# A change to a kernel

A Trainium2 kernel in raw Bass. Each change is traced through the code before it is run; then its result is given, and at the end why.

## The inputs

From the reference program:

~~~python
D_MODEL = 2048
BATCH = 1
SEQ = 512
DEPTH = 1
CHUNK = 64
EPS = 1e-6
SSM_WIDTH = D_MODEL // 4
SSM_GROUP = 16
SSM_GROUPS = SSM_WIDTH // SSM_GROUP
SSM_STATE = 64
MLSTM_WIDTH = D_MODEL - SSM_WIDTH
MLSTM_HEADS = 4
MLSTM_HEAD_DIM = MLSTM_WIDTH // MLSTM_HEADS
CONV_WIDTH = 4
PEER_HEADS = 8
PEER_QUERY_DIM = 256
PEER_NKEYS = 128
PEER_TOPK = 16
PEER_EXPERTS = PEER_NKEYS * PEER_NKEYS
PEER_TOKEN_BLOCK = 128
IN_SPLITS = (SSM_WIDTH, MLSTM_WIDTH, MLSTM_WIDTH, MLSTM_HEADS, MLSTM_HEADS, D_MODEL, D_MODEL)
IN_WIDTH = sum(IN_SPLITS)
IN_OFFSETS = tuple(int(o) for o in np.cumsum(IN_SPLITS)[:-1])
kernel_name = 'hybrid_s5_mlstm_peer_block'
~~~

The reference program's inputs, by name, type and shape:

~~~text
x: float32 [1, 512, 2048]
norm1_g: float32 [1, 2048]
w_in: float32 [1, 2048, 7688]
lam_re: float32 [1, 32, 64]
lam_im: float32 [1, 32, 64]
log_dt: float32 [1, 32]
b_re: float32 [1, 32, 64, 16]
b_im: float32 [1, 32, 64, 16]
c_re: float32 [1, 32, 16, 64]
c_im: float32 [1, 32, 16, 64]
d_skip: float32 [1, 512]
w_glu: float32 [1, 512, 4096]
conv_w: float32 [1, 4, 1536]
conv_b: float32 [1, 1536]
w_q: float32 [1, 4, 384, 384]
w_k: float32 [1, 4, 384, 384]
w_v: float32 [1, 4, 384, 384]
b_i: float32 [1, 4]
b_f: float32 [1, 4]
mh_gain: float32 [1, 1536]
mlstm_skip: float32 [1, 1536]
w_mlstm_out: float32 [1, 1536, 2048]
w_out: float32 [1, 2048, 2048]
norm2_g: float32 [1, 2048]
w_query: float32 [1, 2048, 2048]
key1: float32 [1, 8, 128, 128]
key2: float32 [1, 8, 128, 128]
expert_u: float32 [1, 16384, 2048]
expert_v: float32 [1, 16384, 2048]
norm_f_g: float32 [2048]
~~~

## The kernel

This version passes the check below. Parts that the changes do not touch are left out, as marked.

~~~python
from contextlib import ExitStack
import numpy as np
import concourse.bass as bass
from concourse import mybir
ALU = mybir.AluOpType
ACT = mybir.ActivationFunctionType
AX_X = mybir.AxisListType.X
F32 = mybir.dt.float32
F32R = mybir.dt.float32r
I32 = mybir.dt.int32
U32 = mybir.dt.uint32
P = 128
T = 512
D = 2048
KC = D // P
# ... lines 16 to 18 left out
STATE, GROUP, GROUPS = 64, 16, 32
PH, NKEY, TOPK = 8, 128, 16
EPS = 1e-6
UNIT = 2048
# ... lines 23 to 35 stand in the diff
EARLY = GROUPS_E
U_PAIR = U_DOWN + 4 * (EARLY - 1)
N_STREAM = U_PAIR + 8 * (GROUPS_E - EARLY) + 4
GROUPS_D = GROUPS_E // 2
# ... lines 40 to 45 stand in the diff
LOG2E, LN2_HI, LN2_LO = 1.4426950408889634, 0.693359375, -2.12194440e-4
ROUND = 12582912.0
# ... lines 48 to 50 left out
def build(nc, a, out_d):
    ctx = ExitStack()
    with ctx:
        base = (nc.sbuf_base + 63) // 64 * 64
        room = nc.sbuf_usable_end - base
        def S(name, shape, dt, kb):
            size = 4 * int(np.prod(shape[1:]))
            assert kb * 1024 + size <= room, (name, kb * 1024 + size, room)
            return nc.alloc_sbuf_tensor_at(name, shape, dt, offset=base + int(kb * 1024))
        def sem(name):
            return ctx.enter_context(nc.semaphore(name))
# ... lines 62 to 65 left out
        ones = S("ones", [P, P], F32, 202.75)
        ones_r = S("ones_r", [P, P], F32R, 203.25)
        ident = S("ident", [P, P], F32, 203.75)
# ... lines 69 to 74 stand in the diff
        xt = S("xt", [P, 2, T], F32, 184)
        sqf = S("sqf", [P, 2, T], F32, 192)
        sq_sum = S("sq_sum", [P, T], F32, 200)
# ... lines 78 to 146 left out
        h2 = S("h2", [P, KC, T], F32, 48)
        t_hi = S("t_hi", [P, KC, T], F32R, 96)
        t_lo = S("t_lo", [P, KC, T], F32R, 128)
# ... lines 150 to 168 left out
        slot = S("slot", [P, 3, TB, PH, TOPK], F32, 176)
        sgl = S("sgl", [P, 2, T], F32, 192)
# ... lines 171 to 190 stand in the diff
        hg = S("hg", [P, KC - FIN_V, T], F32, 148)
# ... lines 192 to 194 left out
        mm = [bank("mm0"), bank("mm1")]
        sb_ = [bank("sc0"), bank("sc1")]
        dn, st = bank("dn"), bank("st")
        pv = [bank("pv0"), bank("pv1")]
        heads_out = [pv[0], pv[1], st]
        qkv_bank = [mm[0], mm[1], sb_[0], sb_[1], mm[0], mm[1], mm[0], mm[1], mm[0], mm[1]]
        bank_parts = [b[:].rearrange("p (t a j) -> p t a j", t=2, a=2) for b in (pv[0], pv[1], sb_[0], sb_[1])]
# ... lines 202 to 207 stand in the diff
        xm_d = nc.dram_tensor("xm_d", (MC, 2, P, T), F32R).ap()
        xc_d = nc.dram_tensor("xc_d", (MC, 2, P, T), F32R).ap()
# ... lines 210 to 219 stand in the diff
        proj_done, proj_free = sem("proj_done"), sem("proj_free")
        vec_in, x_in = sem("vec_in"), [sem(f"x_in{i}") for i in range(4)]
        wif_in, craw_in = sem("wif_in"), sem("craw_in")
        const_done = sem("const_done")
        sq_done, qsum_done, ssq_done, rt_done = sem("sq_done"), sem("qsum_done"), sem("ssq_done"), sem("rt_done")
# ... lines 225 to 228 left out
        small_done, chunk_done = sem("small_done"), sem("chunk_done")
# ... lines 230 to 250 left out
        qp_done, qhi_done, qlo_done = sem("qp_done"), sem("qhi_done"), sem("qlo_done")
# ... lines 252 to 254 left out
        tr_done, trc_done = sem("tr_done"), sem("trc_done")
# ... lines 256 to 258 left out
        up_out, up_in = [sem("up_out0"), sem("up_out1")], [sem("up_in0"), sem("up_in1")]
# ... lines 260 to 271 stand in the diff
        dve_step, pool_step = sem("dve_step"), sem("pool_step")
# ... lines 273 to 277 left out
        def _(sp):
            for i in range(4):
                sp.dma_start(x[:, 4 * i:4 * i + 4, :], a["xT"][:, 4 * i:4 * i + 4, :]).then_inc(x_in[i], 16)
                if i == 0:
                    sp.dma_start(raw[:, 0, :], a["stream"][0]).then_inc(raw_in[0], 16)
            sp.dma_start(raw[:, 1, :], a["stream"][1]).then_inc(raw_in[1], 16)
            with sp.Fori(1, U_DOWN // 2) as m:
                for k in range(2):
                    sp.wait_ge(hi_done, 2 * m + k - 1)
                    sp.wait_ge(lo_done, 2 * m + k - 1)
                    sp.dma_start(raw[:, k, :], a["stream"][2 * m + k]).then_inc(raw_in[k], 16)
            gg_src = g_d.rearrange("n i (g j) t -> g i n (j t)", j=8)
            def load_down(g, v):
                sp.wait_ge(hi_done, U_DOWN + 8 * g + v - 1)
                sp.wait_ge(lo_done, U_DOWN + 8 * g + v - 1)
                sp.dma_start(raw[:, v % 2, :], a["stream"][U_DOWN + 8 * g + 4 * (v % 2) + v // 2])\
                    .then_inc(raw_in[v % 2], 16)
            for g in range(GROUPS_D - 1):
                for v in range(8):
# ... lines 297 to 301 left out
                    if v == 0:
                        sp.wait_ge(proj_done, O_UP + N_UP)
                        if g:
                            sp.wait_ge(gated_done, 8 * g)
# ... lines 306 to 312 stand in the diff
                sp.wait_ge(done, n)
                sp.dma_start(out_d[:, c0:c1, :], fin[:, c0:c1, :]).then_inc(fin_out, 16)
# ... lines 315 to 320 left out
            sp.wait_ge(fin_out, 16 * 6)
        @block.gpsimd
        def _(pool):
            n = [0]
            def step(ins):
                n[0] += 1
                ins.then_inc(pool_step, 1)
                pool.wait_ge(pool_step, n[0])
# ... lines 329 to 461 left out
            pool.wait_ge(hflo_done, MC)
# ... lines 463 to 481 stand in the diff
                pool.tensor_tensor(wlo[:, nk, :], raw[:, nk, :], whi[:, nk, :].bitcast(F32), ALU.subtract)\
                    .then_inc(lo_done, 1)
            pool.wait_ge(proj_free, O_UP)
            pool.dma_start(h2_d, h2[:]).then_inc(h2_copied, 16)
            pool.wait_ge(khi_done, 1)
            pool.wait_ge(lo_done, U_HEAD + 4)
            pool.tensor_tensor(key_lo, key_raw[:], key_hi.bitcast(F32), ALU.subtract).then_inc(klo_done, 1)
            def indices(hd):
                for r in range(2):
                    pool.wait_ge(eq_done, 2 * hd + r + 1)
                    for tb in range(TB):
                        e = eqs[r][:, tb * TOPK:(tb + 1) * TOPK, :]
                        last = pool.tensor_tensor(
                            e, e, i12[:, r, tb, :].unsqueeze(1).to_broadcast([P, TOPK, TOPK]), ALU.mult)
# ... lines 496 to 552 stand in the diff
                pool.tensor_tensor(fin[:, d, :], hg[:, d - FIN_V, :], rs[:], ALU.mult).then_inc(finp_done, 1)
        @block.scalar
        def _(act):
            def met():
                act.wait_ge(const_done, 4)
            def split_hi(m, k, free=None):
# ... lines 559 to 561 left out
                act.activation(whi[:, k, :], raw[:, k, :], ACT.Copy).then_inc(hi_done, 1)
            def next_hi(m, k, free):
                nm, nk = (m, 1) if k == 0 else (m + 1, 0)
                split_hi(nm, nk, free)
# ... lines 566 to 568 left out
            act.wait_ge(const_done, 4)
# ... lines 570 to 680 left out
            def head(h):
# ... lines 682 to 686 left out
                def weights(s):
                    act.wait_ge(en_done, 4 * h + s + 1)
                    act.activation(ex[:, s % 2, 0:T - P * s], ex[:, s % 2, 0:T - P * s], ACT.Exp).then_inc(ex_done, 1)
# ... lines 690 to 769 left out
            def norm_high(d):
# ... lines 771 to 774 left out
                else:
                    act.wait_ge(qp_done, 2)
                act.activation(t_hi[:, d, :], xt[:, d % 2, :], ACT.Copy).then_inc(ahi_done, 1)
            def first_query(k):
                act.wait_ge(qs_done, k + 1)
                act.activation(qq_hi[:, k, :], tq[:, k, :], ACT.Copy).then_inc(qhi_done, 1)
# ... lines 781 to 785 left out
            next_hi(U_HEAD // 2 + 1, 0, (qp_done, 2))
            for d in range(12, KC):
# ... lines 788 to 822 stand in the diff
                queries(hd)
                softmax_exp(hd - 1)
                ups(hd)
# ... lines 826 to 832 stand in the diff
                    for v in range(3):
# ... lines 834 to 839 stand in the diff
                    act.wait_ge(gst_out[s2], 16 * r2)
                    for s in range(4):
                        m, n = U_HOT // 2 + 2 * block_no + s // 2, 4 * block_no + s
                        next_hi(m, s % 2, (proj_done, O_UP + N_HOT + n))
                        for b in range(4):
                            act.wait_ge(hot_used, 8 + 4 * n + b + 1)
                            act.activation(gst[:, s2, :, 8 * s + 2 * b:8 * s + 2 * b + 2],
# ... lines 847 to 853 stand in the diff
                act.wait_ge(gated_done, n + 1)
                act.activation(actb[:, par, 0, v, :], gl[:, v % 2, :], ACT.Copy).then_inc(acthi_done, 1)
            with act.Fori(0, (U_DOWN - 8 - U_PLAIN) // 4) as r:
                for s in range(4):
# ... lines 858 to 870 stand in the diff
                else:
                    act.wait_ge(v_done, 16 * g + 2 * v)
                split_hi((U_DOWN + v + 1) // 2 + 4 * g, (v + 1) % 2)
            act.wait_ge(proj_done, O_UP + N_UP)
# ... lines 875 to 881 left out
            def squares(chunks):
                for d in chunks:
                    act.wait_ge(qsum_done, KC + 1 + d)
                    act.wait_ge(acct_free, d // 4 + 1)
                    act.wait_ge(v_free, 8 + 16 * (GROUPS_D - 1) + d + 1)
                    act.activation(sqf[:, d % 2, :], h2[:, d, :], ACT.Square).then_inc(sq_done, 1)
# ... lines 888 to 905 left out
        def _(dve):
            n = [0]
            def step(ins):
                n[0] += 1
                ins.then_inc(dve_step, 1)
                dve.wait_ge(dve_step, n[0])
# ... lines 912 to 927 left out
            def next_lo(m, k):
                nm, nk = (m, 1) if k == 0 else (m + 1, 0)
                split_lo(nm, nk)
# ... lines 931 to 1047 left out
            for i in range(1, 9):
                c0, s0 = ptab[:, 0, i - 1, :], ptab[:, 1, i - 1, :]
# ... lines 1050 to 1054 left out
            def conv(n, k):
# ... lines 1056 to 1060 left out
                for lag in (1, 2, 3):
                    ins = dve.scalar_tensor_tensor(o[:, lag:T], i[:, 0:T - lag], tap[3 - lag], o[:, lag:T],
# ... lines 1063 to 1161 left out
            with dve.Fori(0, SC) as c:
# ... lines 1163 to 1168 left out
                for k in range(4):
# ... lines 1170 to 1176 left out
                    for lv in range(5, 9):
# ... lines 1178 to 1183 left out
                        ins = dve.scalar_tensor_tensor(ts_[:, w:2 * w], tc_[:, 0:w], psin, dtmp[:, 1, 0:w],
# ... lines 1185 to 1252 left out
            def qkv(h, j):
                dve.wait_ge(qkv_hi_done, 10 * h + j + 1)
                src = qkv_bank[j]
                if j < 3:
                    ins = dve.tensor_tensor(q_lo[:, j, :], src[:], q_hi[:, j, :].bitcast(F32), ALU.subtract)
                elif j < 6:
                    ins = dve.scalar_tensor_tensor(k_lo[:, j - 3, :], src[:], HD ** -0.5,
                                                   k_hi[:, j - 3, :].bitcast(F32), ALU.mult, ALU.subtract)
                else:
                    ins = dve.tensor_tensor(v_lo[:, j - 6, :], src[:, 0:HD], v_hi[:, j - 6, :].bitcast(F32),
# ... lines 1263 to 1473 left out
            def gates(one, hd):
# ... lines 1475 to 1479 left out
                for r in range(2):
                    dve.wait_ge(eqm_done, 2 * hd + r + 1)
                    dve.tensor_reduce(slot[:, 1 + r, :, hd, :], eqs[r].rearrange("p (b k) a -> p b k a", b=TB),
                                      AX_X, ALU.add).then_inc(slot_done, 1)
# ... lines 1484 to 1493 left out
            gates(one, PH - 1)
            dve.wait_ge(trc_done, 3)
            dve.tensor_tensor(gate_lo[:, 0:TD], dn[:, 0:TD], gate_hi[:, 0:TD].bitcast(F32), ALU.subtract)\
# ... lines 1497 to 1513 stand in the diff
            iota_b = iota[:].unsqueeze(1).to_broadcast([P, 8, P])
            dve.wait_ge(h2_copied, 16)
            lo_cols = gate_lo[:].rearrange("p (n w) -> p n w", w=8)
            def hot_rows(n8, b):
                dve.wait_ge(hot_used, 4 * n8 + 4)
                dve.tensor_tensor(hot_j[:, b, :, :], iota_b, j_cols[:, n8, :].unsqueeze(2).to_broadcast([P, 8, P]),
                                  ALU.is_equal).then_inc(hotj_done, 1)
# ... lines 1521 to 1529 stand in the diff
                for b in range(4):
                    dve.wait_ge(gcopy_done, 4 * n8 + b + 1)
# ... lines 1532 to 1553 stand in the diff
                                  ALU.mult).then_inc(gated_done, 1)
            def act_low(par, v, n):
                dve.wait_ge(acthi_done, n + 1)
                dve.tensor_tensor(actb[:, par, 1, v, :], gl[:, v % 2, :], actb[:, par, 0, v, :].bitcast(F32),
                                  ALU.subtract).then_inc(actlo_done, 1)
            def down_lo(g, v):
                split_lo((U_DOWN + v + 1) // 2 + 4 * g, (v + 1) % 2)
            def add_down(g, q):
                for b in range(4):
                    dve.wait_ge(v_done, 16 * g + 4 * q + b + 1)
# ... lines 1564 to 1586 stand in the diff
                        dve.wait_ge(gn_in, 16 * g + 16)
                    dve.wait_ge(upn_in[v % 2], 64 * g + 16 * (v // 2) + 16)
# ... lines 1589 to 1591 left out
                        add_down(g, v // 2)
# ... lines 1593 to 1609 stand in the diff
            def add_gathered():
# ... lines 1611 to 1614 left out
            last = BATCH * (GROUPS_D - 2)
            for v in range(8):
# ... lines 1617 to 1624 stand in the diff
                    add_gathered()
                if v % 2 == 1:
                    add_down(GROUPS_D - 1, v // 2)
            dve.wait_ge(v_free, 8 + 16 * GROUPS_D)
            norm_scale(2, pv[0])
            dve.sem_inc(small_done, 1)
# ... lines 1631 to 1635 left out
        def _(pe):
            def mm3(out, lh, ll, rh, rl, start, stop):
                pe.matmul(out, lh, rh, start=start, stop=False)
                pe.matmul(out, lh, rl, start=False, stop=False)
                return pe.matmul(out, ll, rh, start=False, stop=stop)
            def w(k, c0, width=P):
                return whi[:, k, c0:c0 + width], wlo[:, k, c0:c0 + width]
            def proj(m, k, o, rh, rl, kc=KC, b=None, c0=0, wait=True):
                if wait:
                    pe.wait_ge(lo_done, 2 * m + k + 1)
                pe.wait_ge(proj_free, o - 1)
                out = mm[k if b is None else b][:]
                for d in range(kc):
                    last = mm3(out, *w(k, c0 + P * d), rh[:, d, :], rl[:, d, :], d == 0, d == kc - 1)
                last.then_inc(proj_done, 1)
# ... lines 1651 to 1845 left out
            pe.wait_ge(lo_done, U_WO + 1)
            pe.wait_ge(proj_free, O_WO - 1)
# ... lines 1848 to 1856 left out
            proj(U_HEAD // 2 - 1, 0, O_UP - 2, mg_hi, mg_lo)
            pe.wait_ge(lo_done, U_HEAD)
            pe.wait_ge(proj_free, O_UP - 2)
# ... lines 1860 to 1867 stand in the diff
                    if first and k == 0:
# ... lines 1869 to 1874 left out
                last.then_inc(qp_done, 1)
            def key_scores(hd):
                for k in range(2):
                    pe.wait_ge(qlo_done, 2 * hd + k + 1)
                    pe.wait_ge(sco_free, 4 * hd)
                    for tb in range(TB):
                        ts_, c = slice(P * tb, P * tb + P), 2 * NKEY * (tb % 2)
                        bank_ = key_bank[k][tb // 2]
                        pe.matmul(bank_[:, c:c + 2 * NKEY].rearrange("p (a j) -> p a j", a=2), qq_hi[:, k, ts_],
                                  key_both[:, :, hd, k, :], start=True, stop=False)
                        last = pe.matmul(bank_[:, c:c + NKEY], qq_lo[:, k, ts_], key_hi[:, hd, k, :],
# ... lines 1886 to 1912 stand in the diff
                    pe.wait_ge(qlo_done, 2 * PH)
                    for v in range(3):
                        for tb in range(TB - 1):
# ... lines 1916 to 1922 stand in the diff
                    m, k, n = U_HOT // 2 + 2 * r + s // 2, s % 2, 4 * r + s
# ... lines 1924 to 1930 stand in the diff
                                if v % 2 == 0:
                                    pe.wait_ge(gps_free, 4 * n + v // 2 + 1)
                                one = pe.matmul(vo[v // 2][:, 2 * P * (v % 2):2 * P * (v % 2) + 2 * P], hot_i[:, k, v, :],
                                                hot_jg[:, k, v, :, :].rearrange("p a j -> p (a j)"), start=True, stop=True)
                                if v % 2 == 1:
                                    one.then_inc(hot_used, 1)
# ... lines 1937 to 1943 stand in the diff
                if v < 2:
# ... lines 1945 to 1955 left out
            pe.wait_ge(gps_free, 4 + 16 * BLOCKS)
            pe.wait_ge(glo_done, 1)
            pe.sem_inc(v_free, 8)
            with pe.Fori(0, GROUPS_D - 1) as g:
                for v in range(8):
                    if v == 2:
                        pe.wait_ge(proj_free, O_UP + N_UP)
                    down(g, v)
            for v in range(8):
                if v == 2:
                    pe.wait_ge(acc_done, SLOTS)
                    for b in range(4):
                        pe.wait_ge(v_free, 8 + 16 * (GROUPS_D - 1) + b + 1)
# ... lines 1969 to 1973 left out
                    pe.wait_ge(acct_free, 4)
# ... lines 1975 to 1981 stand in the diff
            last.then_inc(ssq_done, 1)
# ... lines 1983 to 1985 left out
def _stream(i):
# ... lines 1987 to 1994 left out
    for h in range(HEADS):
# ... lines 1996 to 1998 left out
        b[:, 0:3 * HD], b[:, 3 * HD:5 * HD] = k.reshape(P, -1), v[:, 1:3].reshape(P, -1)
    s[U_YB:U_WO, :, 0:ML_W] = _blocks(i["w_mlstm_out"][0])
# ... lines 2001 to 2009 stand in the diff
# ... lines 2010 to 2031 left out
def _s5_tables(i):
    b_tab = np.zeros((SC + 1, P, 2, P), np.float32)
    c_tab = np.zeros((P, 2, 16, 32), np.float32)
    for g in range(GROUPS):
        c, k, half = g // 8, g // 2 % 4, g % 2
        ch, st = 32 * k + GROUP * half, STATE * half
# ... lines 2038 to 2041 left out
def kernel(**inputs):
# ... lines 2043 to 2051 left out
    keys = np.stack([i["key1"][0], i["key2"][0]], 1)
    arrays = {
# ... lines 2054 to 2059 stand in the diff
    out = nc.dram_tensor("out", (P, KC, T), F32, kind="ExternalOutput").ap()
# ... lines 2061 to 2064 left out
~~~

## The check

Each version is built for the chip and then run in the instruction-level simulator with its race detector on. The run must end, and the outputs must be finite and agree with the reference within bounds. A version can fail by a data race, a semaphore race, a deadlock, NaN or inf, wrong values, a read of memory that it has not written, or a refusal by the build. The simulator fills memory that was never written with NaN and refuses most reads of bytes that still belong to an earlier tile. The race detector takes semaphore waits and drains, with what follows from them, as order. Queue order serves between TensorE's matmuls and transposes, except in the row-tile case below; on another engine it does not order a compute instruction's write after an earlier compute instruction's read, whatever the distance. It also counts as data races, when nothing orders them, two engines on one PSUM bank and 32-partition quadrant, reads included; two matmuls from different row tiles of one tiling mode into one bank and quadrant; and two Pool instructions in which different Q7 cores both read or both write the same 16 partitions, the cores being counted from each operand's start partition. A wait on an engine's compute instruction covers its earlier compute instructions. Most reads of SBUF or PSUM bytes last written under another tensor's name are refused, padding included.

## Change 1, to the kernel above

~~~diff
--- before.py
+++ after.py
@@ -23,13 +23,14 @@
 U_SSM, U_XM, U_Z, U_GA, U_GB = 0, 4, 16, 28, 44
 U_GLU, U_QKV, U_YB, U_WO = 60, 68, 76, 92
 U_HEAD = 108
-U_FILL = U_HEAD + 6 * PH
+HEAD_UPS = 2
+U_FILL = U_HEAD + (2 + HEAD_UPS) * PH
 U_HOT = U_FILL + 4
 GROUPS_E = 32
 TD = T - P
 BLOCKS = TD // 32
 N_UP = 4 * GROUPS_E
-N_FILL, N_HOT = 4 * PH, 4 * PH + 4
+N_FILL, N_HOT = HEAD_UPS * PH, HEAD_UPS * PH + 4
 N_PLAIN = N_HOT + 4 * BLOCKS
 U_PLAIN = U_HOT + 4 * BLOCKS
 U_DOWN = U_FILL + N_UP - N_FILL
@@ -40,6 +41,8 @@
 SLOTS = PH * TOPK
 FIN_V = 11
 BATCH = 9
+HOT_DOTS = 4 * BLOCKS
+DOT_TILES = 50
 O_GLU, O_QKV, O_YB, O_WO, O_UP = 60, 92, 132, 148, 164
 V_G1, V_G2, V_GF, V_DSKIP, V_CW, V_CB, V_GAIN, V_SKIP = 0, 16, 32, 48, 52, 100, 112, 124
 V_LRE, V_LIM, V_LDT, V_BI, V_BF, N_VEC = 136, 152, 168, 184, 185, 186
@@ -69,6 +72,7 @@
         tri = S("tri", [P, P], F32, 204.25)
         iota = S("iota", [P, P], F32, 204.75)
         rs = S("rs", [P, T], F32, 205.25)
+        ident_r = S("ident_r", [P, P], F32R, 201)
         sq = S("sq", [P, 2, T], F32, 176)
         ms = S("ms", [P, T], F32, 180)
         nt = S("nt", [P, T], F32, 182)
@@ -171,20 +175,20 @@
         slot_t = S("slot_t", [P, 2, T], F32, 82)
         gate_hi = S("gate_hi", [P, T], F32R, 80)
         gate_lo = S("gate_lo", [P, T], F32, 86)
-        hot_i = S("hot_i", [P, 2, 8, P], F32R, 48)
-        hot_j = S("hot_j", [P, 2, 8, P], F32, 56)
+        hot_i = S("hot_i", [P, 2, 8, T], F32R, 96)[:, :, :, TD:T]
+        hot_j = S("hot_j", [P, 2, 8, T], F32R, 128)[:, :, :, TD:T]
         hot_jg = S("hot_jg", [P, 2, 8, 2, P], F32R, 64)
         gst = S("gst", [P, 2, P, 32], F32, 160)
         gl = S("gl", [P, 2, TD], F32, 196)
         gg = S("gg", [P, 2, 6144], F32, 80)[:, :, 0:BLOCKS * 256].rearrange("p r (n w) -> p r n w", w=256)
         actb = S("actb", [P, 2, 11264], F32R, 116)[:, :, 0:16 * TD].rearrange("p r (a j t) -> p r a j t", a=2, t=TD)
-        idx_f = S("idx_f", [P, 4, SLOTS], F32, 88)
-        tok = S("tok", [P, 1], F32, 90)
-        idx_v = S("idx_v", [P, 4, SLOTS], U32, 92)
-        idx_e = S("idx_e", [P, SLOTS], U32, 94)
-        gate3 = S("gate3", [P, SLOTS], F32, 94.5)
-        el = S("el", [P, SLOTS], F32, 95)
-        ac = S("ac", [P, SLOTS], F32, 95.5)
+        t_tok = S("t_tok", [P, D], F32, 88)
+        gu = [S(f"gu{i}", [P, D], F32, kb) for i, kb in enumerate((48, 56, 160, 168, 176, 184))]
+        idx = S("idx", [P, SLOTS], U32, 199)
+        gate3 = S("gate3", [P, SLOTS], F32, 199.5)
+        dots = S("dots", [P, SLOTS], F32, 200)
+        ac = S("ac", [P, SLOTS], F32, 200.5)
+        sq_fin = S("sq_fin", [P, T], F32, 92)
         acc = S("acc", [P, D], F32, 96)
         gv = [S(f"gv{i}", [P, D], F32, kb) for i, kb in enumerate((140, 148, 184))]
         sql = S("sql", [P, 4, T], F32, 140)
@@ -202,6 +206,7 @@
         vo = [pv[0], pv[1], sb_[0], sb_[1]]
         vo2 = [vo, [mm[0], mm[1], dn, st]]
         key_bank = [[sb_[0], sb_[1]], [dn, st]]
+        tt_bank = [sb_[0], sb_[1], st, sb_[0]]
         hsq = (hs[:, 0, :], hs[:, 1, :], hs2[:])
         eqs = (eq[:], cand[:].rearrange("p b k a -> p (b k) a"))
         spill = nc.dram_tensor("spill", (44, P, T), F32).ap()
@@ -210,10 +215,9 @@
         u_d = nc.dram_tensor("u_d", (SC, 2, P, T), F32R).ap()
         uf_d = nc.dram_tensor("uf_d", (SC, P, T), F32).ap()
         ya_d = nc.dram_tensor("ya_d", (KC, P, T), F32).ap()
-        ev_d = nc.dram_tensor("ev_d", (NKEY * NKEY, D), F32).ap()
         gates_d = nc.dram_tensor("gates_d", (3, HEADS, T), F32).ap()
         h2_d = nc.dram_tensor("h2_d", (P, KC, T), F32).ap()
-        up_d = nc.dram_tensor("up_d", (N_UP, P, T), F32).ap()
+        up_d = nc.dram_tensor("up_d", (N_UP, P, TD), F32).ap()
         g_d = nc.dram_tensor("g_d", (BLOCKS, P, P, 32), F32).ap()
         raw_in = [sem("raw_in0"), sem("raw_in1")]
         hi_done, lo_done = sem("hi_done"), sem("lo_done")
@@ -260,12 +264,13 @@
         h2_copied, g_in = sem("h2_copied"), sem("g_in")
         gated_done, acthi_done, actlo_done = sem("gated_done"), sem("acthi_done"), sem("actlo_done")
         v_done, v_free, half_done = sem("v_done"), sem("v_free"), sem("half_done")
-        el_in, ac_done, acc_done = sem("el_in"), sem("ac_done"), sem("acc_done")
-        gv_in = [sem(f"gv_in{i}") for i in range(3)]
+        row_in = [sem(f"row_in{i}") for i in range(4)]
+        dot_done, ac_done, acc_done = sem("dot_done"), sem("ac_done"), sem("acc_done")
+        plain_fills = (SLOTS - HOT_DOTS) // 4
+        row_fills = [plain_fills + HOT_DOTS // 2, plain_fills + HOT_DOTS // 2, plain_fills]
         acct_done, acct_free = sem("acct_done"), sem("acct_free")
         qc_done, qs_done = sem("qc_done"), sem("qs_done")
         gn_in, upn_in = sem("gn_in"), [sem("upn_in0"), sem("upn_in1")]
-        ev_out = sem("ev_out")
         fin_done, fin_out = sem("fin_done"), sem("fin_out")
         finp_done, hg_done = sem("finp_done"), sem("hg_done")
         sql_done = sem("sql_done")
@@ -306,7 +311,7 @@
                         sp.dma_start(gg[:, (g + 1) % 2, :, :], gg_src[g + 1]).then_inc(gn_in, 16)
                     sp.wait_ge(actlo_done, 8 * g + v + 7)
                     sp.wait_ge(up_out[v % 2], 64 * g + 16 * (v // 2) + 80)
-                    sp.dma_start(gl[:, v % 2, :], up_d[8 * g + 8 + v, :, 0:TD]).then_inc(upn_in[v % 2], 16)
+                    sp.dma_start(gl[:, v % 2, :], up_d[8 * g + 8 + v]).then_inc(upn_in[v % 2], 16)
             for v in range(8):
                 load_down(GROUPS_D - 1, v)
             def store(done, c0, c1, n):
@@ -463,19 +468,19 @@
             pool.dma_start(key_raw[:], a["keys"]).then_inc(key_in, 16)
             for b in range(2):
                 pool.dma_start(xres[:, b, :], a["xT"][:, b, :]).then_inc(xr_in[b], 16)
-            def add_square(r, d, buf, b):
+            def add_square(r, d, total, buf, b):
                 pool.wait_ge(qsum_done, (KC + 1) * r + d + 1)
                 pool.wait_ge(sq_done, KC * (r + 1) + d + 1)
-                pool.tensor_tensor(sq_sum[:], sq_sum[:], buf[:, b, :], ALU.add).then_inc(qsum_done, 1)
+                pool.tensor_tensor(total[:], total[:], buf[:, b, :], ALU.add).then_inc(qsum_done, 1)
             pool.wait_ge(pv_free, MC)
             pool.memset(sq_sum[:], 0.0).then_inc(qsum_done, 1)
             with pool.Fori(0, KC // 2 - 1) as p:
                 for b in range(2):
-                    add_square(0, 2 * p + b, sq, b)
+                    add_square(0, 2 * p + b, sq_sum, sq, b)
                     pool.wait_ge(proj_free, O_WO + 2 * p + b + 1)
                     pool.dma_start(xres[:, b, :], a["xT"][:, 2 * p + b + 2, :]).then_inc(xr_in[b], 16)
             for b in range(2):
-                add_square(0, KC - 2 + b, sq, b)
+                add_square(0, KC - 2 + b, sq_sum, sq, b)
             def next_lo(m, k):
                 nm, nk = (m, 1) if k == 0 else (m + 1, 0)
                 pool.wait_ge(hi_done, 2 * nm + nk + 1)
@@ -496,57 +501,61 @@
                     last.then_inc(eqm_done, 1)
             def head_lo(hd, units):
                 for n in units:
-                    next_lo(U_HEAD // 2 + 3 * hd + n // 2, n % 2)
-            head_lo(0, range(3, 6))
+                    next_lo(U_HEAD // 2 + 2 * hd + n // 2, n % 2)
+            head_lo(0, (3,))
             with pool.Fori(1, PH) as hd:
                 head_lo(hd, (0, 1))
                 indices(hd - 1)
-                head_lo(hd, (2, 3, 4, 5))
+                head_lo(hd, (2, 3))
             next_lo(U_FILL // 2, 0)
             indices(PH - 1)
             for jj in (1, 2, 3):
                 next_lo((U_FILL + jj) // 2, jj % 2)
+            def row_dots(s):
+                b = s % 2 if s < HOT_DOTS else 2 + (s - HOT_DOTS) % 4
+                pool.indirect_dma_start(gu[b][:], None, a["eu"],
+                                        bass.IndirectOffsetOnAxis(ap=idx[:, s:s + 1], axis=0))\
+                    .then_inc(row_in[b if b < 2 else b - 2], 16)
+            pool.wait_ge(small_done, 2)
+            pool.wait_ge(trc_done, 7)
+            row_dots(0)
+            row_dots(1)
+            for s in range(HOT_DOTS):
+                next_lo((U_HOT + s) // 2, s % 2)
+                if s < HOT_DOTS - 2:
+                    pool.wait_ge(dot_done, s + 1)
+                    row_dots(s + 2)
             pool.wait_ge(hot_used, 8 + 16 * BLOCKS)
-            pool.dma_start(h2[:], h2_d).then_inc(h2_copied, 16)
             for b in range(2):
                 pool.wait_ge(gst_out[b], 16 * (BLOCKS // 2))
+            for s in range(HOT_DOTS, SLOTS):
+                if s >= HOT_DOTS + 4:
+                    pool.wait_ge(dot_done, s - 3)
+                row_dots(s)
+            pool.dma_start(h2[:], h2_d).then_inc(h2_copied, 16)
+            pool.wait_ge(dot_done, SLOTS)
             gg_src = g_d.rearrange("n i (g j) t -> g i n (j t)", j=8)
             pool.dma_start(gg[:, 0, :, :], gg_src[0]).then_inc(g_in, 16)
             def load_up(n, k):
                 pool.wait_ge(up_out[k], 16 * (n // 2) + 16)
-                pool.dma_start(gl[:, k, :], up_d[n, :, 0:TD]).then_inc(up_in[k], 16)
+                pool.dma_start(gl[:, k, :], up_d[n]).then_inc(up_in[k], 16)
             for v in range(8):
                 if v >= 2:
                     pool.wait_ge(actlo_done, v - 1)
                 load_up(v, v % 2)
             pool.wait_ge(proj_done, O_UP + N_UP)
-            pool.wait_ge(small_done, 2)
-            pool.wait_ge(ev_out, 16 * N_UP)
-            ups_flat = up_d.rearrange("n p (t o) -> (n p t) o", o=1)
-            def activations(b):
-                for s in range(BATCH * b, min(BATCH * (b + 1), SLOTS)):
-                    pool.indirect_dma_start(el[:, s:s + 1], None, ups_flat,
-                                            bass.IndirectOffsetOnAxis(ap=idx_e[:, s:s + 1], axis=0)).then_inc(el_in, 16)
             def rows(s):
                 if s >= 3:
                     pool.wait_ge(acc_done, s - 2)
-                pool.indirect_dma_start(gv[s % 3][:], None, ev_d,
-                                        bass.IndirectOffsetOnAxis(ap=idx_v[:, 0, s:s + 1], axis=0))\
-                    .then_inc(gv_in[s % 3], 16)
-            for s in range(3):
-                rows(s)
-            for k in range(2):
-                pool.wait_ge(up_out[k], 16 * (N_UP // 2))
-            activations(0)
-            for s in range(3, SLOTS):
-                if s % BATCH == 3:
-                    pool.wait_ge(ac_done, s // BATCH + 1)
-                    activations(s // BATCH + 1)
+                pool.indirect_dma_start(gv[s % 3][:], None, a["ev"],
+                                        bass.IndirectOffsetOnAxis(ap=idx[:, s:s + 1], axis=0))\
+                    .then_inc(row_in[s % 3], 16)
+            for s in range(SLOTS):
                 rows(s)
             pool.wait_ge(gated_done, N_UP)
-            pool.memset(sq_sum[:], 0.0).then_inc(qsum_done, 1)
+            pool.memset(sq_fin[:], 0.0).then_inc(qsum_done, 1)
             for d in range(KC - 4):
-                add_square(1, d, sqf, d % 2)
+                add_square(1, d, sq_fin, sqf, d % 2)
             pool.wait_ge(small_done, 3)
             for d in range(FIN_V, KC):
                 pool.wait_ge(hg_done, d - FIN_V + 1)
@@ -788,35 +797,30 @@
                 norm_high(d)
             for k in range(2):
                 first_query(k)
-            ev_dst = ev_d.rearrange("(g i j) (q c) -> g q i j c", i=P, j=4, q=4)
-            def gather_rows(g, q):
-                act.dma_start(ev_dst[g, q], a["stream"][U_DOWN + 4 * g + q].rearrange("i (j c) -> i j c", j=4))\
-                    .then_inc(ev_out, 16)
             def stored_up(half, k):
                 n = 2 * half + k
                 act.wait_ge(proj_done, O_UP + n + 1)
                 act.wait_ge(up_out[k], 16 * half)
-                act.activation(sgl[:, k, :], mm[k][:], ACT.Gelu_apprx_tanh).then_inc(proj_free, 1)
+                act.activation(sgl[:, k, 0:TD], mm[k][:, 0:TD], ACT.Gelu_apprx_tanh).then_inc(proj_free, 1)
                 act.wait_ge(proj_free, O_UP + n + 1)
-                act.dma_start(up_d[n], sgl[:, k, :]).then_inc(up_out[k], 16)
+                act.dma_start(up_d[n], sgl[:, k, 0:TD]).then_inc(up_out[k], 16)
             def queries(hd):
-                m = U_HEAD // 2 + 3 * hd
-                for k in range(2):
-                    next_hi(m, k, (proj_done, O_UP + 4 * hd) if k == 0 else (qp_done, 2 * hd + 1))
+                m = U_HEAD // 2 + 2 * hd
+                for k in range(2):
+                    next_hi(m, k, (proj_done, O_UP + 2 * hd) if k == 0 else (qp_done, 2 * hd + 1))
                     act.wait_ge(qp_done, 2 * hd + k + 1)
                     act.wait_ge(sco_done, 2 * hd)
                     act.activation(qq_hi[:, k, :], pv[k][:], ACT.Copy).then_inc(qhi_done, 1)
             def ups(hd, first=False):
-                m = U_HEAD // 2 + 3 * hd
-                for jj in range(4):
+                m = U_HEAD // 2 + 2 * hd
+                for jj in range(HEAD_UPS):
                     if jj or not first:
-                        next_hi(m + 1 + jj // 2, jj % 2,
-                                (qp_done, 2 * hd + 2) if jj == 0 else (proj_done, O_UP + 4 * hd + jj))
-                    stored_up(2 * hd + jj // 2, jj % 2)
-                    gather_rows(hd, jj)
+                        next_hi(m + 1, jj, (qp_done, 2 * hd + 2) if jj == 0 else (proj_done, O_UP + 2 * hd + 1))
+                    stored_up(hd, jj)
             def softmax_exp(hd):
                 act.wait_ge(gsub_done, hd + 1)
                 act.activation(ge[:], ge[:], ACT.Exp).then_inc(gexp_done, 1)
+            act.activation(ident_r[:], ident[:], ACT.Copy).then_inc(const_done, 1)
             act.wait_ge(klo_done, 1)
             ups(0, first=True)
             with act.Fori(1, PH) as hd:
@@ -826,7 +830,6 @@
             for jj in range(4):
                 next_hi((U_FILL + jj) // 2, jj % 2, (proj_done, O_UP + N_FILL + jj))
                 stored_up((N_FILL + jj) // 2, jj % 2)
-                gather_rows(PH, jj)
                 if jj == 1:
                     softmax_exp(PH - 1)
                 if jj == 2:
@@ -834,6 +837,12 @@
                         act.wait_ge(tr_done, v + 1)
                         act.activation(gate_hi[:, 0:TD] if v == 0 else slot_t[:, v - 1, 0:TD],
                                        (dn, pv[0], pv[1])[v][:, 0:TD], ACT.Copy).then_inc(trc_done, 1)
+                    for q in range(3):
+                        act.wait_ge(tr_done, 3 + q + 1)
+                        act.activation(t_tok[:, T * q:T * q + T], tt_bank[q][:], ACT.Copy).then_inc(trc_done, 1)
+                if jj == 3:
+                    act.wait_ge(tr_done, 7)
+                    act.activation(t_tok[:, 3 * T:D], tt_bank[3][:], ACT.Copy).then_inc(trc_done, 1)
             with act.Fori(0, BLOCKS // 2) as r2:
                 for s2 in range(2):
                     block_no = 2 * r2 + s2
@@ -847,7 +856,6 @@
                                            bank_parts[b][:, :, 0, :].rearrange("p t j -> p j t"), ACT.Copy)\
                                 .then_inc(gcopy_done, 1)
                         stored_up(N_HOT // 2 + 2 * block_no + s // 2, s % 2)
-                        gather_rows(N_HOT // 4 + block_no, s)
                     act.wait_ge(gps_free, 4 + 16 * block_no + 16)
                     act.dma_start(g_d[block_no], gst[:, s2, :, :]).then_inc(gst_out[s2], 16)
             def act_high(par, v, n):
@@ -858,13 +866,14 @@
                     m, k = U_PLAIN // 2 + 2 * r + s // 2, s % 2
                     next_hi(m, k, (proj_done, O_UP + N_FILL - U_FILL + 2 * m + k))
                     stored_up(m - (U_FILL - N_FILL) // 2, k)
-                    gather_rows(N_PLAIN // 4 + r, s)
             for v in range(8):
                 m, k = U_DOWN // 2 - 4 + v // 2, v % 2
                 next_hi(m, k, (proj_done, O_UP + N_FILL - U_FILL + 2 * m + k))
                 stored_up(m - (U_FILL - N_FILL) // 2, k)
-                gather_rows(GROUPS_E - 2 + v // 4, v % 4)
                 act_high(1, v, v)
+                if v == 1:
+                    act.wait_ge(dot_done, SLOTS)
+                    act.activation(dots[:], dots[:], ACT.Gelu_apprx_tanh).then_inc(ac_done, 1)
             def down_hi(g, v):
                 if v % 2 == 1:
                     act.wait_ge(half_done, 4 * g + v // 2 + 1)
@@ -1497,17 +1506,7 @@
                 .then_inc(glo_done, 1)
             dve.wait_ge(slot_done, 2 * PH)
             gate_g, i_g, j_g = (slot[:, v, TB - 1, :, :].rearrange("p h k -> p (h k)") for v in range(3))
-            step(dve.tensor_tensor(idx_f[:, 0, :], iota[:], ident[:], ALU.mult))
-            step(dve.tensor_reduce(tok[:], idx_f[:, 0, :], AX_X, ALU.add))
-            step(dve.tensor_scalar(tok[:], tok[:], float(TD), None, ALU.add))
-            step(dve.scalar_tensor_tensor(idx_f[:, 0, :], j_g, float(NKEY), i_g, ALU.mult, ALU.add))
-            dve.scalar_tensor_tensor(idx_e[:], idx_f[:, 0, :], float(T), tok[:].to_broadcast([P, SLOTS]),
-                                     ALU.mult, ALU.add)
-            step(dve.tensor_scalar(idx_f[:, 1, :], j_g, 1.5, 0.25, ALU.subtract, ALU.mult))
-            step(dve.tensor_scalar(idx_f[:, 1, :], idx_f[:, 1, :], ROUND, None, ALU.add))
-            step(dve.tensor_scalar(idx_f[:, 1, :], idx_f[:, 1, :], -ROUND, None, ALU.add))
-            step(dve.scalar_tensor_tensor(idx_f[:, 2, :], idx_f[:, 1, :], 508.0, j_g, ALU.mult, ALU.add))
-            dve.scalar_tensor_tensor(idx_v[:, 0, :], i_g, 4.0, idx_f[:, 2, :], ALU.mult, ALU.add)
+            dve.scalar_tensor_tensor(idx[:], i_g, float(NKEY), j_g, ALU.mult, ALU.add)
             dve.tensor_copy(gate3[:], gate_g).then_inc(small_done, 1)
             i_cols, j_cols = (slot_t[:, v, :].rearrange("p (n w) -> p n w", w=8) for v in range(2))
             g_cols = gate_hi[:].bitcast(F32).rearrange("p (n w) -> p n w", w=8)
@@ -1521,9 +1520,9 @@
                 dve.tensor_tensor(hot_i[:, b, :, :], iota_b, i_cols[:, n8, :].unsqueeze(2).to_broadcast([P, 8, P]),
                                   ALU.is_equal)
                 dve.wait_ge(hotj_done, n8 + 1)
-                dve.tensor_tensor(hot_jg[:, b, :, 0, :], hot_j[:, b, :, :],
+                dve.tensor_tensor(hot_jg[:, b, :, 0, :], hot_j[:, b, :, :].bitcast(F32),
                                   g_cols[:, n8, :].unsqueeze(2).to_broadcast([P, 8, P]), ALU.mult)
-                dve.tensor_tensor(hot_jg[:, b, :, 1, :], hot_j[:, b, :, :],
+                dve.tensor_tensor(hot_jg[:, b, :, 1, :], hot_j[:, b, :, :].bitcast(F32),
                                   lo_cols[:, n8, :].unsqueeze(2).to_broadcast([P, 8, P]), ALU.mult)\
                     .then_inc(hot_done, 1)
             def gather(n8, s2, s):
@@ -1532,22 +1531,25 @@
                     part = gst[:, s2, :, 8 * s + 2 * b:8 * s + 2 * b + 2]
                     dve.tensor_tensor(part, part, bank_parts[b][:, :, 1, :].rearrange("p t j -> p j t"), ALU.add)\
                         .then_inc(gps_free, 1)
+            def dot(s):
+                if s < HOT_DOTS:
+                    b, filled, fill = s % 2, row_in[s % 2], s // 2 + 1
+                else:
+                    q = (s - HOT_DOTS) % 4
+                    b, filled, fill = 2 + q, row_in[q], (s - HOT_DOTS) // 4 + 1 + (HOT_DOTS // 2 if q < 2 else 0)
+                dve.wait_ge(filled, 16 * fill)
+                dve.tensor_tensor_reduce(gu[b][:], gu[b][:], t_tok[:], 1.0, 0.0, ALU.mult, ALU.add,
+                                         dot_cols[:, s, :]).then_inc(dot_done, 1)
+            dot_cols = dots[:].rearrange("p (s o) -> p s o", o=1)
             dve.sem_inc(gps_free, 4)
             dve.wait_ge(glo_done, 1)
-            dve.wait_ge(lo_done, U_HOT + 1)
+            dve.wait_ge(trc_done, 7)
             hot_rows(0, 0)
-            with dve.Fori(0, BLOCKS // 2 - 1) as r:
-                for i in range(8):
-                    m = U_HOT // 2 + 4 * r + i // 2
-                    next_lo(m, i % 2)
-                    hot_rows(8 * r + i + 1, (i + 1) % 2)
-                    gather(8 * r + i, i // 4, i % 4)
-            for i in range(8):
-                r = BLOCKS // 2 - 1
-                next_lo(U_HOT // 2 + 4 * r + i // 2, i % 2)
-                if i < 7:
-                    hot_rows(8 * r + i + 1, (i + 1) % 2)
-                gather(8 * r + i, i // 4, i % 4)
+            for at in range(HOT_DOTS):
+                if at < HOT_DOTS - 1:
+                    hot_rows(at + 1, (at + 1) % 2)
+                gather(at, at // 4 % 2, at % 4)
+                dot(at)
             def gate(par, v, n):
                 g3 = gl[:, v % 2, :].rearrange("p (n t) -> p n t", n=BLOCKS)
                 dve.tensor_tensor(g3, g3, gg[:, par, :, :].rearrange("p n (j t) -> p n j t", j=8)[:, :, v, :],
@@ -1564,23 +1566,17 @@
                     dve.tensor_tensor(h2[:, 4 * q + b, 0:TD], h2[:, 4 * q + b, 0:TD], vo2[q % 2][b][:, 0:TD],
                                       ALU.add).then_inc(v_free, 1)
             def weigh(s, b, fill, first=False):
-                dve.wait_ge(gv_in[b], 16 * fill)
+                dve.wait_ge(row_in[b], 16 * row_fills[b] + 16 * fill)
                 if first:
                     dve.tensor_scalar(acc[:], gv[b][:], ac[:, 0:1], None, ALU.mult).then_inc(acc_done, 1)
                 else:
                     dve.wait_ge(acc_done, s)
                     dve.scalar_tensor_tensor(acc[:], gv[b][:], ac_cols[:, s, :], acc[:], ALU.mult, ALU.add)\
                         .then_inc(acc_done, 1)
-            def weights(s0, n, upto):
-                dve.wait_ge(el_in, 16 * upto)
-                dve.tensor_tensor(ac[:, bass.ds(s0, n)], el[:, bass.ds(s0, n)], gate3[:, bass.ds(s0, n)], ALU.mult)\
-                    .then_inc(ac_done, 1)
             ac_cols = ac[:].rearrange("p (s o) -> p s o", o=1)
             def down_group(g, slots, peeled=False):
                 if slots:
                     dve.wait_ge(gn_in, 16 * g + 16)
-                    weights(BATCH * (g - 1), BATCH, BATCH * g)
-                    dve.wait_ge(ac_done, g)
                 for v in range(8):
                     down_lo(g, v)
                     if v == 0 and not slots:
@@ -1593,17 +1589,25 @@
                     if slots:
                         for c in (range(2) if v == 0 else range(v + 1, v + 2)):
                             weigh(BATCH * (g - 1) + c, c % 3, 3 * (g - 1) + c // 3 + 1, peeled and c == 0)
-            with dve.Fori(U_PLAIN // 2, U_DOWN // 2 - 4) as m:
-                for k in range(2):
-                    next_lo(m, k)
+            dve.wait_ge(lo_done, U_PLAIN + 1)
+            s = HOT_DOTS
+            for at in range(U_DOWN - 8 - U_PLAIN):
+                next_lo((U_PLAIN + at) // 2, at % 2)
+                while s < min(SLOTS, HOT_DOTS + (SLOTS - HOT_DOTS) * (at + 1) // DOT_TILES):
+                    dot(s)
+                    s += 1
+            assert s == SLOTS
             dve.wait_ge(g_in, 16)
             for v in range(8):
                 next_lo(U_DOWN // 2 - 4 + v // 2, v % 2)
                 dve.wait_ge(up_in[v % 2], 16 * (v // 2) + 16)
                 gate(0, v, v)
                 act_low(1, v, v)
+            dve.wait_ge(ac_done, 1)
+            dve.tensor_tensor(ac[:], dots[:], gate3[:], ALU.mult).then_inc(ac_done, 1)
             dve.wait_ge(h2_copied, 32)
             down_group(0, False)
+            dve.wait_ge(ac_done, 2)
             down_group(1, True, peeled=True)
             with dve.Fori(2, GROUPS_D - 1) as g:
                 down_group(g, True)
@@ -1617,8 +1621,6 @@
                 if v < 7:
                     down_lo(GROUPS_D - 1, v)
                 if v == 0:
-                    weights(last, SLOTS - last, SLOTS)
-                    dve.wait_ge(ac_done, GROUPS_D - 1)
                     for s in range(last, SLOTS):
                         weigh(s, s % 3, s // 3 + 1)
                 if v == 2:
@@ -1860,8 +1862,16 @@
             for d in range(KC - 1):
                 output_chunk(1, d).then_inc(u3_done, 1)
             output_chunk(1, KC - 1).then_inc(proj_done, 1)
+            def up_chunk(k, d):
+                return mm3(mm[k][:, 0:TD], *w(k, P * d), t_hi[:, d, 0:TD], t_lo[:, d, 0:TD], d == 0, d == KC - 1)
+            def up_tile(m, k, n):
+                pe.wait_ge(lo_done, 2 * m + k + 1)
+                pe.wait_ge(proj_free, O_UP + n - 1)
+                for d in range(KC):
+                    last = up_chunk(k, d)
+                last.then_inc(proj_done, 1)
             def query(hd, k, first=False):
-                pe.wait_ge(lo_done, U_HEAD + 6 * hd + k + 1)
+                pe.wait_ge(lo_done, U_HEAD + 4 * hd + k + 1)
                 if not first:
                     pe.wait_ge(qlo_done, 2 * hd)
                 for d in range(KC):
@@ -1886,27 +1896,30 @@
                                          start=False, stop=True)
                     last.then_inc(sco_done, 1)
             def head_up(hd, jj):
-                proj(U_HEAD // 2 + 3 * hd + 1 + jj // 2, jj % 2, O_UP + 4 * hd + jj, t_hi, t_lo)
+                up_tile(U_HEAD // 2 + 2 * hd + 1, jj, 2 * hd + jj)
             query(0, 0, first=True)
             query(0, 1, first=True)
             pe.wait_ge(lo_done, U_HEAD + 3)
             pe.wait_ge(proj_free, O_UP - 1)
             for d in range(KC):
                 pe.wait_ge(alo_done[d % 2], KC + KC // 2 + d // 2 + 1)
-                last = mm3(mm[0][:], *w(0, P * d), t_hi[:, d, :], t_lo[:, d, :], d == 0, d == KC - 1)
+                last = up_chunk(0, d)
             last.then_inc(proj_done, 1)
             head_up(0, 1)
             pe.wait_ge(klo_done, 1)
             key_scores(0)
-            for jj in (2, 3):
-                head_up(0, jj)
             with pe.Fori(1, PH) as hd:
                 for k in range(2):
                     query(hd, k)
                 head_up(hd, 0)
                 key_scores(hd)
-                for jj in (1, 2, 3):
-                    head_up(hd, jj)
+                head_up(hd, 1)
+            def token_rows(q):
+                for d in range(4 * q, 4 * q + 4):
+                    out = tt_bank[q][:, P * (d % 4):P * (d % 4) + P]
+                    pe.matmul(out, t_hi[:, d, TD:T], ident_r[:], start=True, stop=False)
+                    last = pe.matmul(out, t_lo[:, d, TD:T], ident_r[:], start=False, stop=True)
+                last.then_inc(tr_done, 1)
             for jj in range(4):
                 if jj == 3:
                     pe.wait_ge(slot_done, 2 * PH)
@@ -1916,7 +1929,13 @@
                             last = pe.transpose((dn, pv[0], pv[1])[v][:, P * tb:P * tb + P],
                                                 slot[:, v, tb, :, :].rearrange("p h k -> p (h k)"), ident[:])
                         last.then_inc(tr_done, 1)
-                proj((U_FILL + jj) // 2, jj % 2, O_UP + N_FILL + jj, t_hi, t_lo)
+                    pe.wait_ge(const_done, 6)
+                    for q in range(3):
+                        token_rows(q)
+                up_tile((U_FILL + jj) // 2, jj % 2, N_FILL + jj)
+            pe.wait_ge(trc_done, 4)
+            token_rows(3)
+            pe.wait_ge(trc_done, 7)
             pe.sem_inc(hot_used, 8)
             with pe.Fori(0, BLOCKS) as r:
                 for s in range(4):
@@ -1924,7 +1943,7 @@
                     pe.wait_ge(lo_done, 2 * m + k + 1)
                     pe.wait_ge(proj_free, O_UP + N_HOT + n - 1)
                     for d in range(KC):
-                        last = mm3(mm[k][:], *w(k, P * d), t_hi[:, d, :], t_lo[:, d, :], d == 0, d == KC - 1)
+                        last = up_chunk(k, d)
                         if d == 7:
                             pe.wait_ge(hot_done, n + 1)
                             for v in range(8):
@@ -1937,7 +1956,7 @@
                     last.then_inc(proj_done, 1)
             with pe.Fori(U_PLAIN // 2, U_DOWN // 2) as m:
                 for k in range(2):
-                    proj(m, k, O_UP + N_FILL - U_FILL + 2 * m + k, t_hi, t_lo)
+                    up_tile(m, k, N_FILL - U_FILL + 2 * m + k)
             def down(g, v):
                 q, h, k = v // 2, v % 2, v % 2
                 pe.wait_ge(lo_done, U_DOWN + 8 * g + v + 1)
@@ -1975,7 +1994,7 @@
                 down(GROUPS_D - 1, v)
             pe.wait_ge(qsum_done, (KC + 1) + 1 + KC - 4)
             pe.wait_ge(v_free, 8 + 16 * (GROUPS_D - 1) + 12)
-            pe.matmul(pv[0][:], ones[:], sq_sum[:], start=True, stop=False)
+            pe.matmul(pv[0][:], ones[:], sq_fin[:], start=True, stop=False)
             for d in range(4):
                 pe.wait_ge(sql_done, d + 1)
                 last = pe.matmul(pv[0][:], ones[:], sql[:, d, :], start=False, stop=(d == 3))
@@ -2001,9 +2020,9 @@
     s[U_WO:U_HEAD] = _blocks(i["w_out"][0])
     up = i["expert_u"][0].reshape(P, P, KC, P).transpose(1, 3, 2, 0).reshape(P, P, UNIT)
     down = i["expert_v"][0].reshape(P, GROUPS_E, 4, 4, 512).transpose(1, 3, 0, 2, 4).reshape(4 * GROUPS_E, P, UNIT)
-    heads = s[U_HEAD:U_FILL].reshape(PH, 6, P, UNIT)
+    heads = s[U_HEAD:U_FILL].reshape(PH, 2 + HEAD_UPS, P, UNIT)
     heads[:, 0:2] = _blocks(i["w_query"][0]).reshape(PH, 2, P, UNIT)
-    heads[:, 2:6] = up[0:N_FILL].reshape(PH, 4, P, UNIT)
+    heads[:, 2:] = up[0:N_FILL].reshape(PH, HEAD_UPS, P, UNIT)
     s[U_FILL:U_DOWN] = up[N_FILL:4 * EARLY]
     s[U_DOWN:U_PAIR] = down[0:4 * (EARLY - 1)]
     s[U_PAIR:N_STREAM - 4:2] = up[4 * EARLY:]
@@ -2054,6 +2073,7 @@
         "xT": np.ascontiguousarray(i["x"][0].reshape(T, KC, P).transpose(2, 1, 0)),
         "stream": _stream(i), "vecs": _vectors(i), "wif": wif, "b_tab": b_tab, "c_tab": c_tab,
         "keys": np.ascontiguousarray(keys.transpose(3, 0, 1, 2)),
+        "eu": np.ascontiguousarray(i["expert_u"][0]), "ev": np.ascontiguousarray(i["expert_v"][0]),
     }
     nc = _bacc.Bacc("TRN2", target_bir_lowering=False, num_devices=1)
     args = {n: nc.dram_tensor(n, v.shape, F32, kind="ExternalInput").ap() for n, v in arrays.items()}
~~~

### Trace

1. Hunks in order.
- Constants: `HEAD_UPS = 2`, so `U_FILL` = 108+32 = 140, `U_HOT` = 144, `U_PLAIN` = 192, `U_DOWN` = 252; `HOT_DOTS` = 48, `DOT_TILES` = 50.
- SBUF: `ident_r` at 201 KiB; `hot_i`/`hot_j` in the last-block columns at 96 and 128; `t_tok` at 88; six `gu` buffers at 48, 56, 160, 168, 176, 184; `idx`, `gate3`, `dots`, `ac` at 199 to 201; `sq_fin` at 92.
- `tt_bank`; `ev_d` goes, `up_d` narrows; `row_in[0..3]` and `dot_done` replace `gv_in`, `el_in`, `ev_out`.
- SP load drops its `0:TD` slice. Pool: `add_square` takes a total, head units shrink, `row_dots` is added, `h2` reload moves, `rows` reads `a["ev"]`.
- ACT: no `gather_rows`, narrower Gelu, `ident_r`, `t_tok` copies, Gelu of `dots`.
- DVE: direct `idx`, unrolled hot loop with `dot`, weights once.
- PE: `up_tile`, `token_rows`, `sq_fin`. Host: `heads`, `eu`, `ev`.

2. Unit counts. Each head has 2 query and 2 up units; head 7 ends at unit 139, fill is 140 to 143, hot 144 to 191. The plain loop has 252-8-192 = 52 trips; ACT runs 52//4 = 13 blocks of four. Dots: at trip 49, 48+80*50//50 = 128, so all 128 slots are taken. Counts agree.

3. Do `hot_i` and `hot_j` destroy live norm data? `hot_i` is 32 KiB at 96, exactly over `t_hi`, in columns 384 to 511; `up_chunk` reads `0:TD` only. `token_rows` reads `TD:T`, and its last copy gives `trc_done` 7, on which DVE waits before `hot_rows(0, 0)`. ACT waits on `tr_done` 7 before that copy, so the PE reads are over. The overlay holds.

4. `token_rows` counts. `tr_done` is 3 after the slot transposes, then 4, 5, 6; ACT waits on `3 + q + 1`. Bank `sb_[0]` is reused for q=3 after `trc_done` 4, which is the copy of q=0. Within a bank the four column pairs each start and stop before the next, so clearing written-bits spoils no open sum. PE waits on `const_done` 6 and the printed new increment is one; ACT earlier waits on 4. The remaining increment, if any, sits in lines left out; no verdict rests on it.

5. Can the hot phase hang? At s the pool makes the low part of unit 144+s+1 before waiting on `dot_done` s+1. PE trip s needs unit 144+s, already made at s-1. `dot(s)` needs `gather(s)`, which needs PE trip s and the ACT copies. Row s+2 comes only after. There is no cycle.

6. Who owned 48 to 64 KiB before `gu[0]` and `gu[1]`? `h2` is 32 KiB at 48, so 48 to 80. The pool issues `pool.dma_start(h2_d, h2[:]).then_inc(h2_copied, 16)`, a read of those bytes. Later it runs `pool.wait_ge(small_done, 2)`, `pool.wait_ge(trc_done, 7)`, `row_dots(0)`, `row_dots(1)`: DMA writes to 48 to 56 and 56 to 64. Does either wait imply that the copy has finished? On DVE, `small_done` is raised by the `gate3` copy, while `dve.wait_ge(h2_copied, 16)` stands after it, before the hot rows. So `small_done` 2 does not carry it.

7. Does `trc_done` 7 carry it? Its chain is ACT copies, `tr_done`, PE transposes and matmuls, `slot_done`, `const_done`, `trc_done` 4. None of the printed links waits on `h2_copied`. Between the copy and `row_dots(0)` the pool waits on `khi_done`, `lo_done`, `eq_done`, `hi_done`; none counts that DMA. Before the change, the first printed writers at 48 and 56 were the DVE hot tensors, directly guarded by the `h2_copied` wait. The new writer is on another issuer and is not behind that guard.

8. Could the common Pool queue order them? The Trainium skill's DMA page says nothing orders DMAs across the 16 engines, and that the completion semaphore is what the author has. A direct copy and an indirect load need not always put the same partition on the same engine, and whether these two do is not traced here. Its note about earlier reads being finished concerns one queue of one engine only. So, by the printed waits alone, read of `h2[:, 0:4, :]` against write of `gu[0]` is unordered, and likewise for `gu[1]`. Some DVE lines in the head phase are left out; nothing printed puts such a wait ahead of `small_done`.

9. `row_in` sharing. Slots 46 and 47 use `row_in[0]` and `row_in[1]`; 48 and 49 use the same two. The pool waits on `gst_out`, which follows `gps_free` 196, i.e. `gather(47)`. `dot(46)` precedes `gather(47)` on DVE, so `row_in[0]` is settled. `dot(47)` follows `gather(47)`: its wait on `row_in[1]` at 384 is not known to have passed when `row_dots(49)` is issued, since `dot_done` is waited on only from slot 52. The DMA page warns exactly of two DMAs in flight on one semaphore. This is a second fault, of the semaphore kind, met much later.

10. Remaining overlays. `gu[2..5]` cover 160 to 192, under `gst`; the pool waits on both `gst_out` at 96. `gg` parity 0 ends at 92 KiB and covers part of `t_tok`; its load follows `dot_done` 128. `actb` parity 1 at 160 is written after `gated_done`, which DVE raises after every dot. `sq_fin` at 92 to 94 is memset before its reads. `row_fills` = [44, 44, 20] matches 24+20, 24+20, 20. The reload of `h2` follows all hot dots? `row_dots(52)` waits `dot_done` 49, so slots 46 and 47 are read; good.

11. Values. `idx` = i*128+j indexes `eu` and `ev` in natural order; the dot is over the token's 2048 normalised channels, then Gelu and the gate product. No wrong number shows.

12. Weighing. The pair of step 6, if unordered, arises at the first `row_dots`, on every schedule by order analysis, though in time the copy is long over. The shared semaphore of step 9 comes 49 rows later. The forecast is a data race on the bytes of `h2`, with the unseen head-phase lines as the main doubt.

Verdict before the run: it fails with a data race (chance of passing: 20 in 100).

### Result

The version failed with a semaphore race.

~~~text
SemaphoreRace: Pool (I-1856) increments semaphore 230:row_in1 from 384 to 400 and is not ordered after DVE (I-8055)'s wait for it >= 384, which can be met by Pool (I-1843) (incremented it to 384) and also by this update: on hardware the wait may pass after either.
~~~

## Trying a fix

Step 9 found this fault. DVE (I-8055) is `dot(47)`, waiting for `row_in1` at 16*24 = 384; Pool (I-1843) is row 47 and Pool (I-1856) is row 49, raising it to 400. Pool needs `dot_done` 48 before slot 49. Step 6's unguarded `h2` read gets its wait too.

~~~diff
--- before.py
+++ after.py
@@ -519,4 +519,5 @@
             pool.wait_ge(small_done, 2)
             pool.wait_ge(trc_done, 7)
+            pool.wait_ge(h2_copied, 16)
             row_dots(0)
             row_dots(1)
@@ -529,4 +530,5 @@
             for b in range(2):
                 pool.wait_ge(gst_out[b], 16 * (BLOCKS // 2))
+            pool.wait_ge(dot_done, HOT_DOTS)
             for s in range(HOT_DOTS, SLOTS):
                 if s >= HOT_DOTS + 4:
~~~

`dot_done` 48 follows both hot waits, so rows 48 and 49 are ordered after them. `dot(47)` needs only row 47 and the last gather, so no deadlock arises. Later plain fills wait for the dot four slots back, and the `gv` rows for all 128. The `h2_copied` wait counts an earlier transfer and changes no count. Overlays that rest on lines left out, around `idx`, `ident_r` and the late buffers, remain the doubt. Chance of passing: 76 in 100.

The patched version passed the check.

The run confirms that the two waits together close the race and bring no deadlock; the patched version was not run on a chip. `pool.wait_ge(dot_done, HOT_DOTS)` cures the fault. It gives up the overlap of row 48 with `dot(47)`, since 47 would do for slot 48. "Step 6's unguarded `h2` read" guesses at left-out lines, and no run tested that wait alone.

## Why change 1 failed

For a wait for at least a count of DMA increments, a DMA increment it did not count must be ordered after the wait or after the counted increments; the message applies this rule. Before the change each `gv` buffer had its own `gv_in`, refilled after `acc_done` s - 2. The Trainium skill's DMA page says two DMAs on one semaphore can fill the count early: a chip could read stale parts of `gu[1]`, unlikely over so long a gap (not run).

The trace in hindsight. Step 9 had the fault: `row_in[1]`, 384, slots 47 and 49, with `row_in[0]` cleared. Its words that `dot_done` is waited on only from slot 52 leave out the hot loop's waits, which end at 46 and so do not cover `dot(47)`.

The error is in the ranking. Steps 6 to 8 held the copy `pool.dma_start(h2_d, h2[:]).then_inc(h2_copied, 16)` to be unordered with `row_dots(0)`, although step 8 noted that head-phase lines were unprinted. Step 12 then said that the pair arises "on every schedule" and put it first, while naming those lines as its main doubt. The failing run reported the other fault and did not name this pair. The patched version adds a wait there, so its pass does not show that the pair was a race. The absence of a printed wait was treated as the absence of an order.

Step 9's pair needed no unseen line: the pool's waits, the DVE order `gather(at, at // 4 % 2, at % 4)` before `dot(at)`, and the shared index all stand in the diff. It deserved first place.

To carry over. When two phases of row loads share one DMA semaphore, check that the first increment of the new phase is ordered after the consumer's wait for the last fill of the old one, or after that fill's own increment; a wait on other work issued before that consumer need give neither.
